# A change to a kernel

A Trainium2 kernel in raw Bass. Each change is traced through the code before it is run; then its result is given, and at the end why.

## The inputs

From the reference program:

~~~python
D_MODEL = 1024
BATCH = 1
SEQ = 256
DEPTH = 1
CTX_LEN = 256
GRID_W = 64
POOL_WINDOWS = (2, 4, 8, 16)
POOL_GROUPS = len(POOL_WINDOWS)
POOL_GROUP_DIM = 128
POOL_WIDTH = POOL_GROUPS * POOL_GROUP_DIM
GLA_HEADS = 4
GLA_DK = D_MODEL // 2
GLA_DV = D_MODEL
GLA_HK = GLA_DK // GLA_HEADS
GLA_HV = GLA_DV // GLA_HEADS
GLA_GATE_RANK = 16
GLA_GATE_NORMALIZER = 16.0
GLA_CHUNK = 64
N_BRANCHES = 2
IN_WIDTHS = (POOL_WIDTH, GLA_DK, GLA_DK, GLA_DV, GLA_DV, N_BRANCHES * D_MODEL, 2 * GLA_GATE_RANK)
IN_SPLITS = tuple(int(s) for s in np.cumsum(IN_WIDTHS)[:-1])
D_IN = int(sum(IN_WIDTHS))
N_GROUPS = 4
EXPERTS_PER_GROUP = 8
N_EXPERTS = N_GROUPS * EXPERTS_PER_GROUP
TOP_K_IN_GROUP = 2
D_EXPERT = D_MODEL // 2
MOD_CHUNKS = 6
EPS = 1e-6
DEPTH_2 = 2
CHUNK = 64
RMS_EPS = 1e-6
DN_WIDTH = D_MODEL // 2
DN_DHEAD = 128
DN_HEADS = DN_WIDTH // DN_DHEAD
DN_CONV = 4
SA_WIDTH = D_MODEL // 4
SA_DHEAD = 64
SA_HEADS = SA_WIDTH // SA_DHEAD
SA_DKV = SA_DHEAD
IDX_HEADS = 4
def setup_inputs(seed=0):
    out = dict(first_inputs(seed))
    for name, value in second_inputs(seed + 1).items():
        if name != "x":
            out[name + "_2"] = value
    return out
def setup_inputs(seed=0):
    import zlib
    import numpy as np
    out = dict(_drawn_inputs(seed))
    spreads = {}
    factors = {'router_grp_b': 8.0,
     'router_exp_b': 4.342,
     'hg_lb_2': 8.0,
     'hg_norm_2': 10.397,
     'gla_onorm_g': 2.914,
     'dn_norm_2': 5.892,
     'g_ffn_post_2': 3.044}
    for name, (base, spread) in spreads.items():
        noise = np.random.default_rng([zlib.crc32(name.encode()), seed]).standard_normal(out[name].shape)
        drawn = base * np.exp(spread * noise) if base else spread * noise
        out[name] = jnp.asarray(drawn.astype(out[name].dtype))
    for name, factor in factors.items():
        out[name] = (out[name] * factor).astype(out[name].dtype)
    return out
~~~

## The kernel

This version passes the check below. Parts that the changes do not touch are left out, as marked.

~~~python
from contextlib import ExitStack
import numpy as np
import concourse.bass as bass
from concourse import mybir
ALU = mybir.AluOpType
ACT = mybir.ActivationFunctionType
F32 = mybir.dt.float32
I32 = mybir.dt.int32
AX = mybir.AxisListType
P = 128
D = 1024
T = 256
KT = D // P
TT = T // P
CH = 64
# ... lines 16 to 21 left out
GRID_W = 64
ROWS = T // GRID_W
PADW = GRID_W + 16
# ... lines 25 to 31 left out
SLOTS = 64
FEW = 32
FIXED, LARGE = 8, 8
VISITS, GATHERS = 16, 12
# ... lines 36 to 67 left out
def constants():
    i = np.arange(P)
    r, c = i[:, None], i[None, :]
    same = (r // CH) == (c // CH)
    parts = {
        "ident": r == c,
        "ones": np.ones((P, P)),
        "eps": np.full((P, 1), EPS),
# ... lines 76 to 108 stand in the diff
        offs[k] = (at, v.shape[1])
        at += v.shape[1]
        arrs.append(v)
    return offs, np.ascontiguousarray(np.concatenate(arrs, 1))
# ... lines 113 to 116 left out
NA = sum(n for _, n in ROWS_A)
NB = sum(n for _, n in ROWS_B)
# ... lines 119 to 122 left out
    at = 0
# ... lines 124 to 128 left out
def build(nc, W, out):
    offs, _ = constants()
    ctx = ExitStack()
    with ctx:
        def sb(name, shape, dt=F32):
            return ctx.enter_context(nc.sbuf_tensor(name, shape, dt))
# ... lines 135 to 139 left out
        cst = sb("cst", [P, sum(n for _, n in offs.values())])
        def C(name):
            a, n = offs[name]
            return cst[:, a:a + n]
        ring = sb("ring", [P, 6, SLAB])
        colsA = sb("colsA", [P, NA])
        colsL = sb("colsL", [P, 2, LCOLS])
        logs = sb("logs", [P, 2, 8])
        lbc = sb("lbc", [P, 2, 4])
        mods = sb("mods", [P, 48, 2])
        ada = sb("ada", [P, 8, KT])
        small = sb("small", [P, 64])
        ARENA = 22100
        arena = sb("arena", [P, ARENA])
        xT = sb("xT", [P, KT, T])
        class Area:
            def __init__(self, view, size):
                self.view, self.size, self.at = view, size, 0
            def take(self, *dims):
                n = int(np.prod(dims))
                assert self.at + n <= self.size, (self.at, n, self.size)
# ... lines 161 to 168 left out
        PS = ctx.enter_context(nc.psum_tensor("PS", [P, 8, 512], F32))
# ... lines 170 to 175 left out
        router_in = sem("router_weights_in")
        consts_in = sem("consts_in")
# ... lines 178 to 180 left out
        ml = [sem(f"expert_in{i}") for i in range(6)]
# ... lines 182 to 184 left out
        psum_full = sem("psum_full")
# ... lines 186 to 188 left out
        def S(name):
            return sem(name)
        class Phase:
# ... lines 192 to 208 left out
            def read(self, eng, key):
                u, b, _ = self.at[(self.layer, key)]
                eng.wait_ge(psum_full, u)
                return b
            def place(self, key):
                return self.at[(self.layer, key)][1]
            def freed(self, eng, key):
                _, b, use = self.at[(self.layer, key)]
                eng.wait_ge(psum_free[b], use)
        ph1, ph2, ph3 = Phase(range(1, 8)), Phase(range(4, 8)), Phase([4, 5, 6, 7, 0, 1, 2, 3])
# ... lines 219 to 234 left out
        A1 = Area(arena, ARENA)
# ... lines 236 to 296 left out
        A2 = Area(arena, ARENA)
        h2T = A2.take(KT, T)
        h2n = A2.take(KT, T)
        h2t = A2.take(TT, D)
        hg = A2.take(KT, P)
        s1 = A2.take(512)
        hidt = A2.take(512)
        hid = A2.take(4, P)
        ytok = A2.take(D)
        PT = A2.take(T)
# ... lines 307 to 312 stand in the diff
        lg = A2.take(TT, N_GRP + N_EXP)
        m8 = [A2.take(TT, N_GRP) for _ in range(4)]
        m1 = [A2.take(TT) for _ in range(10)]
        mx1 = A2.take(4)
        rounds_i = A2.take(1).bitcast(I32)
        late_visit = A2.take(1).bitcast(I32)
        late_halves = A2.take(1).bitcast(I32)
        assert A2.at <= 11264
        spare_w1 = [arena[:, o:o + SLAB] for o in (11264, ARENA - SLAB)]
# ... lines 322 to 327 stand in the diff
        M3 = Area(arena[:, 16384:17408], 1024)
        key, place_of, by_place = (M3.take(N_EXP) for _ in range(3))
        expert_at = M3.take(N_EXP).bitcast(I32)
# ... lines 331 to 334 left out
        order_by = arena[:, 17408:17408 + 288].rearrange("p (r e) -> p r e", r=12)
        A3 = Area(arena, ARENA)
# ... lines 337 to 343 left out
        DT, MT, QK, Z = (A3.take(DNH, TT, CH) for _ in range(4))
        BT = [A3.take(DNH, TT, CH) for _ in range(2)]
        XI, XIT = (A3.take(DNH, TT, CH) for _ in range(2))
        Sd = [A3.take(DNH, P) for _ in range(3)]
        u_flat, wk_flat = (A3.take(DNH * T) for _ in range(2))
# ... lines 349 to 383 left out
        tok = sb("tok", [P, 144])
        TK = Area(tok, 144)
        ab = TK.take(TT, 8)
        beta, gt, zt, Gc, eGc, eRc, bG = (TK.take(TT, 4) for _ in range(7))
# ... lines 388 to 391 left out
        g2e, gmix = TK.take(KT), TK.take(KT)
# ... lines 393 to 397 left out
        part = A3.view[:, 16640:16640 + 1024].rearrange("p (n t i c) -> p n t i c", n=2, t=TT, i=2)
# ... lines 399 to 423 left out
        g2b = A3.view[:, 15360:15360 + KT * P].rearrange("p (k c) -> p k c", k=KT)
# ... lines 425 to 435 left out
        at = 0
# ... lines 437 to 477 left out
        for n, after in enumerate((("u", 0), ("gate", 0), ("gate", 1), ("gate", 2))):
# ... lines 479 to 521 left out
        for i, (_, _, parts) in enumerate(SL3):
# ... lines 523 to 530 left out
        def _(pe):
# ... lines 532 to 543 left out
            pe.wait_ge(consts_in, 16)
# ... lines 545 to 614 left out
            def v_product(bank, tokens, weights, first=False, end=False, waits=lambda t: None, ts=range(TT)):
# ... lines 616 to 648 left out
            pe.wait_ge(consts_in, 32)
# ... lines 650 to 758 left out
            def wo_unit(t, j, between=None):
                w = slab("wo", j)
                b = ph2.bank(pe, ("wo", t, j))
# ... lines 762 to 772 left out
            def route(t):
                pe.wait_ge(router_in, 64)
                b = ph2.bank(pe, ("route", t))
# ... lines 776 to 779 left out
            def h2_turned(t):
                for g in range(2):
                    b = ph2.bank(pe, ("h2t", t, g))
# ... lines 783 to 787 left out
            b_ms = ph2.bank(pe, ("ms2", 0))
            wo_unit(1, 0, lambda: h2_sums(b_ms, 0))
            route(0)
            wo_unit(1, 1)
            for j in range(2):
                last_unit1[where1[("wo", j)]] = ("wo", 1, j)
            h2_turned(0)
            h2_sums(ph2.bank(pe, ("ms2", 1)), 1)
# ... lines 796 to 801 left out
            route(1)
            h2_turned(1)
            b = ph2.bank(pe, "rank")
# ... lines 805 to 816 left out
            for _, key in list(ph2.at):
                ph2.freed(pe, key)
# ... lines 819 to 831 left out
            def expert_slab(s, k):
                return ring[:, s, :].rearrange("p (k n) -> p k n", k=k)
            def spare_slab(e, j):
                return (spare_w3 if j else spare_w1[e]).rearrange("p (k n) -> p k n", k=KT)
            def weights_turn(m):
                pe.wait_ge(S("selw_ready"), m)
                for t in range(TT):
# ... lines 839 to 845 stand in the diff
                for j in range(2):
# ... lines 847 to 852 stand in the diff
                            pe.wait_ge(ml[2], i * 8 + 8)
                        elif spare:
                            pe.wait_ge(wm[e], i * 8 + SPARE_BASE[e])
                        else:
                            pe.wait_ge(ml[e], i * 8 + 8)
                    if j and not first:
                        pe.wait_ge(S("pt_ready"), m - 1)
                    for k in range(KT):
# ... lines 861 to 868 stand in the diff
                    last.then_inc(w3_read if j else w1_read, 1)
                if not first:
                    pe.wait_ge(S("y_lo"), i - 1)
# ... lines 872 to 878 left out
                if not first:
# ... lines 880 to 885 left out
                for e in range(2):
                    pe.wait_ge(ml[4 + e], i * 16)
                if spare:
                    pe.wait_ge(early_half, loaded1[2] + 64)
                for n, f in [(n, f) for f in range(4) for n in range(2)] if first else [(n, f) for n in range(2) for f in range(4)]:
                    for e in range(2):
                        last = mm(PS[e * SLOTS:(e + 1) * SLOTS, 6 + n, :], hid[:, f, e * SLOTS:(e + 1) * SLOTS],
                                  expert_slab(4 + e, 4)[:, f, n * 512:(n + 1) * 512], start=(f == 0), stop=(f == 3))
                    if first and f == 1 and n:
# ... lines 895 to 897 left out
            def small_visit(i, m, h, more=True, late=None):
                few = lambda g, e: slice(g * SLOTS + e * FEW, g * SLOTS + (e + 1) * FEW)
# ... lines 900 to 902 left out
                for j in range(2):
                    for e in range(2):
                        if j and e:
                            pe.wait_ge(ml[3], i * 16)
                        elif j and h:
                            pe.wait_ge(wm[2], i * 8 + SPARE_W3_BASE)
                        elif j:
                            pe.wait_ge(ml[2], i * 8 + 8)
                        elif h:
                            pe.wait_ge(wm[e], i * 8 + SPARE_BASE[e])
                        else:
                            pe.wait_ge(ml[e], i * 8 + 8)
                        if j and h == 0 and e == 0:
                            pe.wait_ge(S("pt_ready"), m - 1)
                        w = spare_slab(e, j) if h and not (j and e) else expert_slab(2 * j + e, KT)
                        for k in range(KT):
                            for g in range(2):
                                last = mm(PS[few(g, e), 4 + j, 0:256], hg[:, k, few(h, e)], w[:, k, g * 256:(g + 1) * 256],
# ... lines 921 to 930 left out
                for f in range(4):
                    for g in range(2):
                        rows = slice(g * SLOTS, (g + 1) * SLOTS)
                        last = mm(PS[rows, 4, f * SLOTS:(f + 1) * SLOTS], hidt[:, f * SLOTS:(f + 1) * SLOTS],
# ... lines 935 to 946 left out
                for f in range(4):
                    if f == 0:
                        for e in range(2):
                            pe.wait_ge(ml[4 + e], i * 16)
                    elif f == 2 and late is not None:
                        pe.wait_ge(late_half, late)
                    for n in range(2):
                        for e in range(2):
                            last = mm(PS[few(1 - h if n else h, e), 6 + n, :], hid_few[:, f, e * FEW:(e + 1) * FEW],
                                      expert_slab(4 + e, 4)[:, f, n * 512:(n + 1) * 512], start=(f == 0), stop=(f == 3))
                        if f == 3:
                            last.then_inc(y_full if n else S("y_half"), 1)
            with pe.Fori(0, rounds) as r:
# ... lines 960 to 968 stand in the diff
                    small_visit(pe.snap(r * VISITS + q * 2 + 9), m, 0)
                    small_visit(pe.snap(r * VISITS + q * 2 + 10), m, 1)
                m9 = pe.snap(r * GATHERS + GATHERS)
                small_visit(pe.snap(r * VISITS + 15), m9, 0)
                i9 = pe.snap(r * VISITS + 16)
                pe.wait_ge(S("rounds_ready"), 2)
                late = pe.value_load(late_halves[0:1, 0:1], min_val=LATE_BASE + 64 - 32 * (T // FEW), max_val=LATE_BASE + 32)
                small_visit(i9, m9, 1, more=False, late=pe.snap(late + r * 32))
                pe.wait_ge(S("y_lo"), i9)
                pe.wait_ge(S("pt_ready"), m9)
                for f in range(KT):
                    if f == 4:
                        pe.wait_ge(S("y_hi"), i9)
                    last = scatter(f)
                    if f == 3:
                        last.then_inc(S("moe_lo"), 1)
                last.then_inc(S("scattered"), 1)
            pe.wait_ge(S("g2_ready"), 3)
            for t in range(TT):
                b = ph3.bank(pe, ("entry", t))
                for k in range(KT):
                    if k % 4 == 0:
                        pe.wait_ge(S("sq3"), 2 * t + k // 4 + 1)
                    last = mm(PS[:, b, 0:P], g2b[:, k, :], sc3[:, k, th(t)], start=(k == 0), stop=(k == KT - 1))
# ... lines 993 to 1004 left out
            def half_sums(b, n, t, count):
                for i in range(2):
                    pe.wait_ge(S("part_sums"), count + i)
                    last = mm(PS[:, b, n * P:(n + 1) * P], C("ones"), part[:, n, t, i, :], start=(i == 0), stop=(i == 1))
                last.then_inc(S("summed") if n else psum_full, 1)
            def turn(key, parts):
                b = ph3.bank(pe, key)
                for i, v in enumerate(parts):
                    last = nc.tensor.transpose(PS[:, b, i * P:(i + 1) * P], v, C("ident"))
                last.then_inc(psum_full, 1)
            for l in range(LAYERS):
# ... lines 1016 to 1076 left out
                if l == 0:
                    b = ph3.bank(pe, "x2_sums")
                    for t in range(TT):
                        for i in range(2):
                            pe.wait_ge(S("part_sums"), 2 * t + i + 1)
                            last = mm(PS[:, b, th(t)], C("ones"), part[:, 0, t, i, :], start=(i == 0), stop=(i == 1))
# ... lines 1083 to 1194 left out
                def half_of_cg(i):
                    w, _, c0 = fill[0]
# ... lines 1197 to 1305 left out
                def mixers(k):
                    if k == 6 and not waited:
                        pe.wait_ge(S("oc_ready"), due("oc_ready", 1))
                        waited.append(k)
# ... lines 1310 to 1484 left out
        def _(sp):
            early = offs["one"][0] + 1
            sp.dma_start(cst[:, 0:early], W["consts"][:, 0:early]).then_inc(consts_in, 16)
            for s, name in enumerate(("ctx", "x")):
                sp.dma_start(xraw[:, s, :, :], W[name][0].rearrange("(t p) d -> p t d", p=P)).then_inc(x_in, 16)
            def mod_slab(g, k):
                dst, arrived, _ = mod_place(g, k)
# ... lines 1492 to 1494 left out
            for i, (name, j, src) in enumerate(SL1):
                if i < 3:
                    sp.wait_ge(S("mod_read"), 2 * i + 2)
                else:
                    if i == 3:
                        sp.dma_start(cst[:, early:], W["consts"][:, early:]).then_inc(consts_in, 16)
# ... lines 1501 to 1518 left out
            sp.dma_start(rw[:, :, 0:N_GRP], W["router_grp_w"][0].rearrange("(k p) n -> p k n", p=P)).then_inc(router_in, 16)
            sp.dma_start(rw[:, :, N_GRP:], W["router_exp_w"][0].rearrange("(k p) n -> p k n", p=P)).then_inc(router_in, 16)
            sp.dma_start(rb[0:1, 0:N_GRP], W["router_grp_b"]).then_inc(router_in, 16)
            sp.dma_start(rb[0:1, N_GRP:], W["router_exp_b"]).then_inc(router_in, 16)
            def expert_weights(e):
                for name, s, o, k in (("moe_w1", 0, 0, KT), ("moe_w1", 1, 1, KT), ("moe_w3", 2, 0, KT),
                                      ("moe_w3", 3, 1, KT), ("moe_w2", 4, 0, 4), ("moe_w2", 5, 1, 4)):
                    yield s, W[name][0][bass.ds(e + o, 1)].rearrange("a (p k) n -> p (a k) n", p=P), k
            def fetch(s, src, k):
                sp.dma_start(ring[:, s, :].rearrange("p (k n) -> p k n", k=k), src).then_inc(ml[s], 16)
            def fetch_half(s, src, part, arrived):
                k = src.shape[1] // 2
                sp.dma_start(ring[:, s, part * 2048:(part + 1) * 2048].rearrange("p (k n) -> p k n", k=k),
                             src[:, part * k:(part + 1) * k, :]).then_inc(arrived, 16)
            def fetch_spare(e, src):
                sp.dma_start(spare_w1[e].rearrange("p (k n) -> p k n", k=KT), src).then_inc(wm[e], 16)
            first = {s: (src, k) for s, src, k in expert_weights(0)}
            second = {s: src for s, src, k in expert_weights(2)}
            fetch(4, *first[4])
            sp.wait_ge(S("mod_turned"), 3)
            fetch(5, *first[5])
            fetch_spare(0, second[0])
            ph1.read(sp, ("gbr", 1, 1))
            fetch(3, *first[3])
            for i in range(len(SL1) - 3, len(SL1)):
                (ph2 if last_unit1[i][0] == "wo" else ph1).read(sp, last_unit1[i])
                fetch(i % 3, *first[i % 3])
                if i == len(SL1) - 3:
                    sp.wait_ge(S("mixed_ready"), 4)
# ... lines 1548 to 1553 stand in the diff
            visits = sp.snap(rounds * PAIRS)
            def expert_pair(v):
                return [sp.value_load(expert_at[0:1, bass.ds((v % PAIRS) * 2 + e, 1)], min_val=0, max_val=N_EXP - 1)
                        for e in range(2)]
            def source(name, e):
                return W[name][0][bass.ds(e, 1)].rearrange("a (p k) n -> p (a k) n", p=P)
            def refill(v, spare, now, following):
                sp.wait_ge(w1_read, v)
                for e in range(2):
                    if spare:
                        fetch_spare(e, source("moe_w1", following[e]))
                    else:
                        fetch(e, source("moe_w1", following[e]), KT)
                sp.wait_ge(w3_read, v)
                fetch(3, source("moe_w3", now[1]), KT)
                second_matrix_to_come(spare, following)
                sp.wait_ge(y_full, v)
                for e in range(2):
                    fetch(4 + e, source("moe_w2", now[e]), 4)
            def second_matrix_to_come(spare, following):
                if spare:
                    fetch_spare_w3(source("moe_w3", following[0]))
                else:
                    fetch(2, source("moe_w3", following[0]), KT)
            def first_refill(now, following):
                sp.wait_ge(half_read, loaded1[0] + 1)
                for e in range(2):
                    fetch_half(e, source("moe_w1", following[e]), 0, early_half)
                sp.wait_ge(w1_read, 1)
# ... lines 1583 to 1589 stand in the diff
                    fetch_half(4 + e, source("moe_w2", now[e]), 0, early_half)
                sp.wait_ge(y_full, 1)
                for e in range(2):
                    fetch_half(4 + e, source("moe_w2", now[e]), 1, ml[4 + e])
            def late_refill(v, n, now, following):
                def first_matrix(e):
                    if n == 1:
                        fetch_spare(e, source("moe_w1", following[e]))
                    else:
                        fetch(e, source("moe_w1", following[e]), KT)
                sp.wait_ge(w3_read, v)
                fetch(3, source("moe_w3", now[1]), KT)
# ... lines 1602 to 1604 left out
                if n == 2:
                    for part in range(2):
                        for e in range(2):
                            fetch_half(4 + e, source("moe_w2", now[e]), part, late_half if part else ml[4 + e])
                    return
                for e in range(2):
                    fetch(4 + e, source("moe_w2", now[e]), 4)
# ... lines 1612 to 1615 left out
            sp.sem_inc(late_half, 32 * (T // FEW))
# ... lines 1617 to 1619 left out
            with sp.Fori(1, sp.snap(rounds * (PAIRS // 2) - 2)) as q:
                for n in range(2):
                    v = sp.snap(q * 2 + 1 + n)
                    refill(v, n == 1, expert_pair(v), expert_pair(sp.snap(q * 2 + 2 + n)))
            sp.wait_ge(S("rounds_ready"), 2)
            lv = sp.value_load(late_visit[0:1, 0:1], min_val=PAIRS - 3, max_val=T // FEW * PAIRS - 3)
            for n in range(3):
                v = sp.snap(lv + n)
                late_refill(v, n, expert_pair(v), expert_pair(sp.snap(lv + n + 1)) if n < 2 else None)
            for l in range(LAYERS):
                ph3.layer = l
                for i, (name, j, parts) in enumerate(SL3):
                    if l == 0 and i in (0, 2):
                        sp.wait_ge(w3_read if i else w1_read, visits)
                    if l or i >= 3:
                        before = (i - 3) % len(SL3)
                        ph3.layer = l - (i < 3)
                        if before in last_unit3:
                            ph3.read(sp, last_unit3[before])
                        elif SL3[before][0] == "up":
# ... lines 1640 to 1649 left out
                    for q, (wn, r0, r1, c0, c1, o) in enumerate(parts):
                        k, n = (r1 - r0) // P, c1 - c0
                        base = q * k * n if len(parts) > 1 else 0
# ... lines 1653 to 1658 stand in the diff
                sp.wait_ge(S("out_copied"), 3 + g)
                sp.dma_start(out_T[P:2 * P, 512 * g:512 * (g + 1)], outt[:, 1, 512 * g:512 * (g + 1)]).then_inc(out_done, 16)
            sp.wait_ge(out_done, 48)
        @block.scalar
        def _(act):
# ... lines 1664 to 1679 left out
            act.sem_inc(S("silu_c"), 1)
# ... lines 1681 to 1786 left out
            def h2_root_and_shift(t):
                b = ph2.read(act, ("ms2", t))
                rsqrt_mean(rstd2[:, th(t)], D, PS[:, b, 0:P], b, lambda e: ph2.freed(e, ("ms2", t))).then_inc(S("rstd2_ready"), 1)
# ... lines 1790 to 1811 left out
            def gathered_low(i):
                act.wait_ge(S("gathered"), act.snap(i * 2 - 1))
                A(hg[:, 0:4, :], PS[:, 6, :].rearrange("p (k s) -> p k s", k=4), ACT.Copy).then_inc(S("hg_lo"), 1)
            def visit(i, m):
                act.wait_ge(w1_read, i)
                A(s1, PS[:, 4, :], ACT.Silu).then_inc(S("s1_ready"), 1)
                gathered_low(m + 1)
                act.wait_ge(S("hid_turned"), i)
                A(hid.rearrange("p f s -> p (f s)"), PS[:, 4, :], ACT.Copy).then_inc(S("hid_ready"), 1)
                act.wait_ge(S("y_half"), i)
                A(ytok[:, 0:512], PS[:, 6, :], ACT.Copy).then_inc(S("y_lo"), 1)
# ... lines 1823 to 1856 left out
            for l in range(LAYERS):
# ... lines 1858 to 2055 left out
                for g in range(4):
                    if g == 3 and l + 1 == LAYERS:
# ... lines 2058 to 2060 left out
                        act.sem_inc(S("out_copied"), 1)
# ... lines 2062 to 2070 left out
        def _(dve):
# ... lines 2072 to 2085 left out
            V.tensor_tensor(hboth[:, :, T:2 * T], xT[:, :, :],
                            rstd[:, T:2 * T].unsqueeze(1).broadcast_to([P, KT, T]), ALU.mult).then_inc(S("normed"), 1)
            V.tensor_tensor(hboth[:, :, 0:T], hboth[:, :, 0:T],
                            rstd[:, 0:T].unsqueeze(1).broadcast_to([P, KT, T]), ALU.mult).then_inc(S("normed"), 1)
# ... lines 2090 to 2182 left out
            dve.wait_ge(consts_in, 32)
# ... lines 2184 to 2187 left out
                    link(V.tensor_tensor_scan(cum[:, d, h, :], C("reset"), la[:, d, h, :], 0.0, ALU.mult, ALU.add))
# ... lines 2189 to 2229 left out
                V.tensor_tensor(o2, both[:, 1], C("rev").unsqueeze(1).broadcast_to([P, TT, P]), ALU.mult)\
# ... lines 2231 to 2308 left out
            dve.sem_inc(S("og_ready"), 1)
# ... lines 2310 to 2334 left out
            def x1_half(t, j):
# ... lines 2336 to 2342 left out
                dve.sem_inc(S("x1_new"), 1)
# ... lines 2344 to 2382 left out
            dve.sem_inc(S("route_arg"), 1)
# ... lines 2384 to 2430 left out
            dve.sem_inc(S("scattered"), 1)
            across = lambda v: v.unsqueeze(1).broadcast_to([P, sorted_n, sorted_n])
            along = lambda v: v.unsqueeze(2).broadcast_to([P, sorted_n, sorted_n])
            def places(r):
                V.tensor_tensor(order_at, across(key[:, 0:sorted_n]), along(key[:, 0:sorted_n]), ALU.is_gt)\
                    .then_inc(S("rank_steps"), 1)
                dve.wait_ge(S("rank_steps"), dve.snap(r * 4 + 1))
                V.tensor_reduce(place_of[:, 0:sorted_n], order_at, AX.X, ALU.add).then_inc(S("rank_steps"), 1)
                dve.wait_ge(S("rank_steps"), dve.snap(r * 4 + 2))
# ... lines 2440 to 2448 left out
            def gathered_high(m):
                dve.wait_ge(S("gathered"), dve.snap(m * 2))
                V.tensor_copy(hg[:, 4:8, :], PS[:, 7, :].rearrange("p (k s) -> p k s", k=4)).then_inc(S("hg_hi"), 1)
# ... lines 2452 to 2477 left out
            def four(i0, m, following):
                rows = [slice(h * SLOTS, (h + 1) * SLOTS) for h in range(2)]
# ... lines 2480 to 2493 left out
            with dve.Fori(0, rounds) as r:
                m0 = dve.snap(r * GATHERS + 1)
# ... lines 2496 to 2498 left out
                with dve.Fori(0, FIXED // 2 - 1) as p:
                    pair(dve.snap(r * VISITS + p + 1), dve.snap(r * GATHERS + p + 1), bass.ds(p * 2 + 2, 2), masks, weigh)
                dve.wait_ge(S("routing"), 4)
                with dve.Fori(0, LARGE // 2) as p:
                    pair(dve.snap(r * VISITS + p + FIXED // 2), dve.snap(r * GATHERS + p + FIXED // 2),
                         bass.ds(p * 2 + FIXED, 2), masks, weigh)
                pair(dve.snap(r * VISITS + 8), dve.snap(r * GATHERS + 8), slice(first_few, first_few + 4),
                     masks_of_four, weigh_four)
                with dve.Fori(0, 3) as q:
                    four(dve.snap(r * VISITS + q * 2 + 9), dve.snap(r * GATHERS + q + 9), bass.ds(q * 4 + first_few + 4, 4))
                four(dve.snap(r * VISITS + 15), dve.snap(r * GATHERS + GATHERS), None)
                V.tensor_scalar(ranks_at[:, :, 0:first_few], ranks_at[:, :, 0:first_few], -float(SLOTS), None, ALU.add)\
# ... lines 2511 to 2513 left out
                dve.wait_ge(S("rank_steps"), dve.snap(r * 4 + 4))
                masks(slice(0, 2))
            dve.wait_ge(S("moe_lo"), rounds)
            for t in range(TT):
                for k in range(KT):
                    if t == 0 and k == 4:
                        dve.wait_ge(S("scattered"), dve.snap(rounds * GATHERS + 1))
# ... lines 2521 to 2526 left out
            for l in range(LAYERS):
# ... lines 2528 to 2533 left out
                if l == 0:
                    for t in range(TT):
                        dve.wait_ge(S("x2_new"), 2 * t + 2)
                        dve.wait_ge(S("rs0_ready"), t + 1)
                        for k in range(KT):
                            V.scalar_tensor_tensor(hT[:, k, th(t)], xT[:, k, th(t)], gmix[:, k:k + 1], rs[:, th(t)],
# ... lines 2540 to 2545 stand in the diff
                def step_sizes():
                    dve.wait_ge(S("dt_steps"), due("dt_steps", 3))
# ... lines 2548 to 2551 left out
                    per_head = lambda v, n: v.rearrange("p t h -> p h t").unsqueeze(3).broadcast_to([P, DNH, TT, n])
                    V.tensor_copy(gx, per_head(gt, P)).then_inc(S("gx_ready"), 1)
                    V.tensor_copy(bx, per_head(beta, CH)).then_inc(S("gx_ready"), 1)
                def conv(dsts, srcs, taps):
                    n = len(taps[0])
                    for d in range(n):
                        done = []
                        for dst, src, w in zip(dsts, srcs, taps):
                            if d == 0:
                                done.append(V.tensor_scalar(dst, src, w[-1], None, ALU.mult))
                            else:
                                done.append(V.scalar_tensor_tensor(dst[:, d:], src[:, 0:T - d], w[n - 1 - d], dst[:, d:],
# ... lines 2564 to 2574 left out
                def index_scores(t):
                    n = 0
                    for par in range(2):
                        ph3.freed(dve, ("is", t, par))
                        for i in range(2):
                            wcol = wi[:, t, 2 * i + par:2 * i + par + 1]
                            other = C("adm")[:, t * T:(t + 1) * T] if n == 0 else score[:, t, :]
# ... lines 2582 to 2604 left out
                dve.sem_inc(S("conv_ready"), 1)
# ... lines 2606 to 2610 left out
                dve.sem_inc(S("Gc_ready"), 1)
                for g in range(2):
                    b = ph3.read(dve, ("Gb", g))
                    for c in range(2):
                        r_ = slice(CH * c, CH * c + CH)
                        own = PS[r_, b, :].rearrange("p (i t c) -> p i t c", i=2, t=TT)[:, :, :, r_]
                        ins = V.tensor_tensor(DT[r_, 2 * g:2 * g + 2], own,
                                              Gc[r_, :, 2 * g:2 * g + 2].rearrange("p t h -> p h t").unsqueeze(3)
# ... lines 2619 to 2623 left out
                dve.sem_inc(S("conv_ready"), 1)
# ... lines 2625 to 2628 left out
                link(V.tensor_tensor(f4(DT), f4(DT), C("chunk_incl").unsqueeze(1).broadcast_to([P, 8, CH]), ALU.mult))
# ... lines 2630 to 2659 left out
                dve.sem_inc(S("MT_ready"), 1)
                conv_tile(2, "av", 1)
                dve.sem_inc(S("conv_ready"), 1)
# ... lines 2663 to 2671 left out
                for t in range(TT):
# ... lines 2673 to 2677 left out
                    dve.sem_inc(S("kvb_ready"), 1)
# ... lines 2679 to 2696 left out
                for t in range(TT):
# ... lines 2698 to 2701 left out
                    dve.sem_inc(S("kvb_ready"), 1)
# ... lines 2703 to 2723 left out
                    ins = V.tensor_tensor_scan(Bc[:, i, :], C("reset")[:, T:2 * T], cf[:, i, :], 0.0, ALU.mult, ALU.add)
# ... lines 2725 to 2737 left out
                def level_scores(lv, mask):
                    for par in range(2):
                        b = ph3.read(dve, ("hs", lv, par))
                        V.tensor_tensor((AT2 if lv else AT)[:, par].rearrange("p i t c -> p (i t) c"),
                                        PS[:, b, 0:4 * CH].rearrange("p (q c) -> p q c", q=4),
                                        C(mask).unsqueeze(1).broadcast_to([P, 4, CH]), ALU.mult).then_inc(psum_free[b], 1)
# ... lines 2744 to 2940 left out
                def whole(t):
                    for g in range(4):
# ... lines 2943 to 2947 left out
                        dve.sem_inc(S("first_copied"), 1)
# ... lines 2949 to 2961 left out
            for g in range(4):
                if g == 3:
# ... lines 2964 to 2966 left out
                    dve.sem_inc(S("out_copied"), 1)
# ... lines 2968 to 2972 left out
                dve.sem_inc(S("first_copied"), 1)
# ... lines 2974 to 2985 left out
        def _(pool):
# ... lines 2987 to 2992 left out
            ph1.freed(pool, "colsL")
            pool.wait_ge(S("mixed_ready"), 4)
            gf = colA("final_norm_g", 0, KT)
            link(nc.gpsimd.tensor_tensor(g2e, gf, gf, ALU.mult))
            nc.gpsimd.tensor_tensor(gmix, gf, colsL[:, 0, 0:KT], ALU.mult).then_inc(S("g2_ready"), 1)
            nc.gpsimd.tensor_scalar(g2e, g2e, EPS, None, ALU.add).then_inc(S("g2_ready"), 1)
            pool.wait_ge(S("g2_ready"), 2)
            ph2.read(pool, ("wo", 1, 1))
            nc.gpsimd.tensor_copy(g2b, g2e.unsqueeze(2).broadcast_to([P, KT, P])).then_inc(S("g2_ready"), 1)
            G = nc.gpsimd
            n = sorted_n
            across = lambda v: v.unsqueeze(1).broadcast_to([P, 12, n])
            pool.wait_ge(S("rounds_ready"), 4)
            def by_order(to, values):
                for r in (slice(0, 12), slice(12, 24)):
# ... lines 3008 to 3013 left out
            by_order(by_place[:, FIXED:], C("iota")[:, FIXED:N_EXP])
            G.tensor_copy(expert_at, by_place).then_inc(S("routing"), 1)
            for t in range(TT):
                by_order(ranks_at[:, t, FIXED:], ranks[:, t, FIXED:])
                by_order(weights_at[:, t, FIXED:], weights[:, t, FIXED:])
            pool.sem_inc(S("routing"), 1)
            for t in range(TT):
                for i in range(2):
                    pool.wait_ge(S("sq3"), 2 * t + i + 1)
                    link(nc.gpsimd.tensor_tensor(pairs_at, sc3[:, 4 * i:4 * i + 2, th(t)],
                                                 sc3[:, 4 * i + 2:4 * i + 4, th(t)], ALU.add))
                    link(nc.gpsimd.tensor_tensor(part[:, 0, t, i, :], pairs_at[:, 0], pairs_at[:, 1], ALU.add))
                    pool.sem_inc(S("part_sums"), 1)
            for l in range(LAYERS):
                ph3.layer = l
                for g in range(2):
                    ph3.freed(pool, ("Gb", g))
                pool.wait_ge(S("qk_normed"), due("qk_normed", 1))
# ... lines 3032 to 3037 stand in the diff
                            ph3.freed(pool, ("bb", g))
                        elif lv >= 2:
                            ph3.freed(pool, ("Z", lv - 2, g))
# ... lines 3041 to 3043 left out
                        nc.gpsimd.tensor_tensor(f4(BT[lv % 2][:, 2 * g:2 * g + 2]), f4(MT[:, 2 * g:2 * g + 2]),
                                                C(f"lv{lv}").unsqueeze(1).broadcast_to([P, 4, CH]), ALU.mult)\
# ... lines 3046 to 3079 left out
_INS = ['x', 'c', 'ctx', 'c_ctx', 'w_mod', 'b_mod', 'norm1_g', 'norm2_g', 'w_in', 'gla_a2_f', 'gla_ab_f', 'gla_a2_b',
        'gla_ab_b', 'gla_onorm_g', 'pool_w', 'pool_scale', 'w_pool_br', 'w_gla_br', 'w_o', 'router_grp_w',
        'router_grp_b', 'router_exp_w', 'router_exp_b', 'moe_w1', 'moe_w3', 'moe_w2', 'final_norm_g', 'w_in_2',
        'dn_conv_2', 'dn_a_log_2', 'dn_dt_bias_2', 'dn_norm_2', 'hg_lb_2', 'hg_norm_2', 'w_out_2', 'g_mix_pre_2',
        'g_mix_post_2', 'g_ffn_pre_2', 'g_ffn_post_2', 'ffn_w_up_2', 'ffn_conv_2', 'ffn_w_down_2']
def kernel(**inputs):
# ... lines 3086 to 3091 left out
    for name in _INS:
        a = _np.ascontiguousarray(inputs[name])
        arrays[f"in_{name}_dram"] = a
        handles[name] = nc.dram_tensor(f"in_{name}_dram", a.shape, _mybir.dt.from_np(a.dtype), kind="ExternalInput").ap()
    table = constants()[1]
    arrays["consts_dram"] = table
    handles["consts"] = nc.dram_tensor("consts_dram", table.shape, _mybir.dt.float32, kind="ExternalInput").ap()
# ... lines 3099 to 3102 left out
~~~

## The check

Each version is built for the chip and then run in the instruction-level simulator with its race detector on. The run must end, and the outputs must be finite and agree with the reference within bounds. A version can fail by a data race, a semaphore race, a deadlock, NaN or inf, wrong values, a read of memory that it has not written, or a refusal by the build. The simulator fills memory that was never written with NaN and refuses most reads of bytes that still belong to an earlier tile.

## Change 1, to the kernel above

~~~diff
--- before.py
+++ after.py
@@ -76,33 +76,33 @@
         "eps_squared": np.full((P, 1), EPS * EPS),
         "one": np.ones((P, 1)),
         "incl": same & (r <= c),
-        "rev": same & (r >= c),
         "blk": same,
         "before": r < c,
     }
     by_chunk = lambda m: np.tile(m[0:CH, 0:CH], (P // CH, 1))
-    for lv in range(6):
-        b = 1 << lv
-        parts[f"lv{lv}"] = by_chunk(((r // (2 * b)) == (c // (2 * b))) & ((r // b) % 2 == 0) & ((c // b) % 2 == 1))
-    parts["diag16"] = by_chunk(((r // 16) == (c // 16)) & (r <= c))
     parts["chunk_ident"] = by_chunk(r == c)
-    parts["chunk_incl"] = by_chunk(r <= c)
     parts["iota"] = np.broadcast_to(np.arange(SLOTS), (P, SLOTS))
     parts["desc"] = np.broadcast_to(N_EXP - np.arange(N_EXP), (P, N_EXP))
     parts["thr"] = np.broadcast_to(np.arange(8) * FEW, (P, 8))
+    parts["rev"] = same & (r >= c)
+    parts["fold"] = (r % 32) == (c % 32)
+    cnt = []
+    g = np.arange(GRID_W)
+    for w in (2, 4, 8, 16):
+        cnt.append(1.0 / (np.minimum(g + w // 2, GRID_W) - np.maximum(g - w // 2, 0)))
+    parts["rcnt"] = np.broadcast_to(np.concatenate(cnt), (P, 4 * GRID_W))
     t = np.arange(T)
     adm = []
     for tt in range(TT):
         q = (tt * P + i)[:, None] // CH
         adm.append(np.where(t[None, :] // CH <= q, 0.0, -BIG))
     parts["adm"] = np.concatenate(adm, 1)
-    cnt = []
-    g = np.arange(GRID_W)
-    for w in (2, 4, 8, 16):
-        cnt.append(1.0 / (np.minimum(g + w // 2, GRID_W) - np.maximum(g - w // 2, 0)))
-    parts["rcnt"] = np.broadcast_to(np.concatenate(cnt), (P, 4 * GRID_W))
+    for lv in range(6):
+        b = 1 << lv
+        parts[f"lv{lv}"] = by_chunk(((r // (2 * b)) == (c // (2 * b))) & ((r // b) % 2 == 0) & ((c // b) % 2 == 1))
+    parts["diag16"] = by_chunk(((r // 16) == (c // 16)) & (r <= c))
+    parts["chunk_incl"] = by_chunk(r <= c)
     parts["reset"] = np.broadcast_to(np.concatenate([t != 0, t % CH != 0]), (P, 2 * T))
-    parts["fold"] = (r % 32) == (c % 32)
     offs, arrs, at = {}, [], 0
     for k, v in parts.items():
         v = np.asarray(v, np.float32)
@@ -307,6 +307,7 @@
         hid_few = hid.rearrange("p f s -> p (f s)")[:, 0:4 * SLOTS].rearrange("p (f s) -> p f s", f=4)
         sel = A2.take(TT, 2, SLOTS)
         selw = A2.take(TT, 2, SLOTS)
+        router_at = A2.at
         rw = A2.take(KT, N_GRP + N_EXP)
         rb = A2.take(N_GRP + N_EXP)
         rstd2 = A2.take(T)
@@ -322,6 +323,11 @@
         M2 = Area(arena[:, 17408:ARENA - SLAB], ARENA - SLAB - 17408)
         m32 = [M2.take(TT, N_EXP) for _ in range(8)]
         ranks = M2.take(TT, N_EXP)
+        assert offs["reset"][0] + 512 - offs["rev"][0] == 4 * 512
+        lent = offs["rev"][0]
+        fourth_parts = [(arena[:, 15360:16384], 0, 2), (sb("lent", [P, 512]), 2, 1), (cst[:, lent:lent + 2048], 3, 4),
+                        (arena[:, router_at:router_at + 512], 7, 1)]
+        fourth_rows = [v[:, 512 * k:512 * (k + 1)] for v, _, n in fourth_parts for k in range(n)]
         weights = small[:, 0:TT * N_EXP].rearrange("p (t n) -> p t n", t=TT)
         part2 = hidt.rearrange("p (t i c) -> p t i c", t=TT, i=2)
         spare_w3 = arena[:, 0:SLAB]
@@ -839,7 +845,7 @@
                     last = nc.tensor.transpose(PS[:, 5, t * P:(t + 1) * P],
                                                selw[:, t].rearrange("p e s -> p (e s)"), C("ident"))
                 last.then_inc(S("pt_turned"), 1)
-            def visit(i, m, spare, first=False):
+            def visit(i, m, spare, first=False, lent=False):
                 pe.wait_ge(S("hg_lo"), m)
                 if not first:
                     pe.wait_ge(S("hg_hi"), m)
@@ -847,6 +853,8 @@
                     for e in range(2):
                         if j and e:
                             pe.wait_ge(ml[3], i * 16)
+                            if lent:
+                                pe.wait_ge(router_in, 64 + 16 * len(fourth_parts))
                         elif j and spare:
                             pe.wait_ge(wm[2], i * 8 + SPARE_W3_BASE)
                         elif j:
@@ -861,8 +869,9 @@
                         if first and not j and k == 4:
                             pe.wait_ge(S("hg_hi"), m)
                         for e in range(2):
-                            last = mm(PS[e * SLOTS:(e + 1) * SLOTS, 4 + j, :], hg[:, k, e * SLOTS:(e + 1) * SLOTS],
-                                      (spare_slab(e, j) if spare and not (j and e) else expert_slab(2 * j + e, KT))[:, k, :],
+                            w = (fourth_rows[k] if lent and j and e else
+                                 (spare_slab(e, j) if spare and not (j and e) else expert_slab(2 * j + e, KT))[:, k, :])
+                            last = mm(PS[e * SLOTS:(e + 1) * SLOTS, 4 + j, :], hg[:, k, e * SLOTS:(e + 1) * SLOTS], w,
                                       start=(k == 0), stop=(k == KT - 1))
                         if first and not j and k == KT // 2 - 1:
                             last.then_inc(half_read, 1)
@@ -960,9 +969,11 @@
                 i0, m0 = pe.snap(r * VISITS + 1), pe.snap(r * GATHERS + 1)
                 gather(m0)
                 visit(i0, m0, False, first=True)
-                with pe.Fori(0, 3) as p:
-                    visit(pe.snap(r * VISITS + p * 2 + 2), pe.snap(r * GATHERS + p * 2 + 2), True)
-                    visit(pe.snap(r * VISITS + p * 2 + 3), pe.snap(r * GATHERS + p * 2 + 3), False)
+                visit(pe.snap(r * VISITS + 2), pe.snap(r * GATHERS + 2), True, lent=True)
+                visit(pe.snap(r * VISITS + 3), pe.snap(r * GATHERS + 3), False)
+                with pe.Fori(0, 2) as p:
+                    visit(pe.snap(r * VISITS + p * 2 + 4), pe.snap(r * GATHERS + p * 2 + 4), True)
+                    visit(pe.snap(r * VISITS + p * 2 + 5), pe.snap(r * GATHERS + p * 2 + 5), False)
                 visit(pe.snap(r * VISITS + 8), pe.snap(r * GATHERS + 8), True)
                 with pe.Fori(0, 3) as q:
                     m = pe.snap(r * GATHERS + q + 9)
@@ -1548,6 +1559,14 @@
                     fetch_spare(1, second[1])
             def fetch_spare_w3(src):
                 sp.dma_start(spare_w3.rearrange("p (k n) -> p k n", k=KT), src).then_inc(wm[2], 16)
+            def fetch_fourth(part):
+                v, k, n = fourth_parts[part]
+                src = W["moe_w3"][0][3:4].rearrange("a (p k) n -> p (a k) n", p=P)
+                sp.dma_start(v.rearrange("p (k n) -> p k n", k=n), src[:, k:k + n]).then_inc(router_in, 16)
+            for part in range(3):
+                fetch_fourth(part)
+            ph2.read(sp, ("route", 1))
+            fetch_fourth(3)
             sp.wait_ge(S("rounds_ready"), 1)
             fetch_spare_w3({s: src for s, src, _ in expert_weights(2)}[2])
             rounds = sp.value_load(rounds_i[0:1, 0:1], min_val=1, max_val=T // FEW)
@@ -1583,7 +1602,7 @@
                 for e in range(2):
                     fetch_half(e, source("moe_w1", following[e]), 1, ml[e])
                 sp.wait_ge(w3_read, 1)
-                fetch(3, source("moe_w3", now[1]), KT)
+                sp.sem_inc(ml[3], 16)
                 second_matrix_to_come(False, following)
                 sp.wait_ge(half_read, loaded1[0] + 2)
                 for e in range(2):
@@ -1653,6 +1672,9 @@
                         dst = (ring[:, i % 3, 0:k * BW].rearrange("p (k n) -> p k n", k=k)[:, :, o:o + n] if name == "b" else
                                ring[:, i % 3, base:base + k * n].rearrange("p (k n) -> p k n", k=k))
                         sp.dma_start(dst, lw(wn, l, r0, r1, c0, c1)).then_inc(ll[i % 3], 16)
+                    if l == 0 and i == 2:
+                        back = offs["adm"][0]
+                        sp.dma_start(cst[:, back:], W["consts"][:, back:]).then_inc(consts_in, 16)
             sp.wait_ge(S("out_copied"), 2)
             sp.dma_start(out_T[0:P, :], outt[:, 0, :]).then_inc(out_done, 16)
             for g in range(2):
@@ -2540,6 +2562,8 @@
                                                    ALU.mult, ALU.mult).then_inc(S("h_ready3"), 1)
                 bc = lambda v: v.unsqueeze(1).broadcast_to([P, TT, 4])
                 ph3.freed(dve, "tk")
+                if l == 0:
+                    dve.wait_ge(consts_in, 48)
                 link(V.tensor_tensor(zt, ab[:, :, 4:8], bc(logs[:, l, 4:8]), ALU.add))
                 V.scalar_tensor_tensor(eRc, zt, -1.0, zt, ALU.mult, ALU.min).then_inc(S("zt_ready"), 1)
                 link(V.tensor_scalar(zt, zt, 0.0, None, ALU.max))
@@ -3032,6 +3056,8 @@
                 link(nc.gpsimd.tensor_copy(glast, eG[:, :, CH - 1:T:CH]))
                 nc.gpsimd.tensor_tensor(eG, eG, cs[:, 0:4, :], ALU.mult).then_inc(S("qdec_ready"), 1)
                 pool.wait_ge(S("MT_ready"), due("MT_ready", 1))
+                if l == 0:
+                    pool.wait_ge(consts_in, 48)
                 for lv in range(6):
                     for g in range(2):
                         if lv == 1:
~~~

### Trace

1. Hunks in order.
   - constants(): the columns are reordered, ending rev, fold, rcnt, adm, lv0-5, diag16, chunk_incl, reset.
   - A2: `router_at` is recorded before rw, rb and rstd2.
   - `fourth_parts` names four homes for one moe_w3 matrix: arena 15360:16384, a new sbuf tensor "lent" [P,512], cst columns from rev for 2048, and arena router_at for 512.
   - visit(): gains `lent`, a wait on router_in for 128, and `fourth_rows[k]` as an operand.
   - PE loop: visits 2 and 3 are peeled and the Fori goes from 3 trips to 2.
   - SP: `fetch_fourth` for parts 0-2, then part 3 after ("route",1).
   - first_refill: the slot 3 fetch becomes `sem_inc(ml[3], 16)`.
   - Phase 3: cst from adm onward is reloaded (consts_in to 48). DVE and Pool wait for 48.

2. Column sum. rev 128, fold 128, rcnt 256, adm 512, lv 6 x 64 = 384, diag16 64, chunk_incl 64, reset 512: total 2048. The assert holds. `early` still ends at "one", which did not move.

3. Weight rows. Part 0 holds k 0-1, part 1 k 2, part 2 k 3-6, part 3 k 7. `fourth_rows` concatenates 2+1+4+1 = 8 entries in k order, each [P,512]. The source view "(p k) n" matches the ordinary fetch, and expert 3 is the odd expert of the second pair. The first 8 sorted places are FIXED, so the constant index `3:4` fits visit 2 of every round.

4. Loop counts. Visits in one round were 1, then 2..7 by three trips, then 8. Now they are 1, 2, 3, then p=0: 4,5 and p=1: 6,7, then 8. The gather numbers match. Even visits remain `spare`.

5. ml[3]. Visit 1 needs 16, from the initial fetch. Visit 2 needs 32: SP adds 16 after `sp.wait_ge(w3_read, 1)`, and PE has passed ml[3]>=16 by then, so no DMA increment is pending. The next fetch on slot 3 brings 48 for visit 3. In a second round, visit 18 reads `fourth_rows` while the ordinary refill still loads slot 3. That copy is redundant, and its count keeps the series whole.

6. Question: can `pe.wait_ge(router_in, 64)` in route() be met by the new DMAs? Four router DMAs give 64 and part 0 would add 16. SP issues part 0 only after `ph2.read(sp, last_unit1[i])` over the last slabs, whose table holds ("wo",1,j). PE issues wo_unit(1,1) after route(0) has passed the 64 wait. With ("wo",1,1) among those reads, all four router DMAs are complete before part 0 is issued. The 128 wait then needs all eight DMAs. Closed.

7. The router area. rw takes 8 x 36 = 288, rb 36, rstd2 256, so 512 columns cover rw, rb and rstd2 columns 0-187. Part 3 is issued after `ph2.read(sp, ("route", 1))`, behind every router matmul. Whether every rstd2 reader precedes route(1) depends on left-out lines.

8. cst. Parts 0-2 follow `sp.wait_ge(S("mixed_ready"), 4)`. The printed early users of rev and reset are in the GLA section. The users of fold are left out. The reload at l == 0, i == 2 follows `sp.wait_ge(w3_read if i else w1_read, visits)`, with i = 2 choosing w3_read, so PE has finished with the borrowed columns. DVE waits for 48 ahead of its adm, chunk_incl and reset uses, and Pool before lv. rev, fold and rcnt are not restored. No printed phase 3 line reads them.

9. Arena 15360:16384. Who else holds it? SLAB is 4096 (two halves of 2048), so spare_w1[0] is 11264:15360 and M3 starts at 16384. The gap is exactly 1024 columns. But an unchanged line says `g2b = A3.view[:, 15360:15360 + KT * P]`. With `A3 = Area(arena, ARENA)` and `self.view = view`, g2b is arena 15360:16384, the very same bytes.

10. When is g2b written? Pool runs `ph2.read(pool, ("wo", 1, 1))` and then `nc.gpsimd.tensor_copy(g2b, ...)`, incrementing g2_ready to 3. This comes before Pool waits for rounds_ready 4, so before the MoE loop. PE reads g2b only after the rounds, at `mm(PS[:, b, 0:P], g2b[:, k, :], ...)` behind g2_ready >= 3.

11. Is Pool's write ordered with part 0's DMA? SP's printed waits before it are ph1/ph2 reads and mixed_ready 4; none is g2_ready. Pool waits for g2_ready 2, mixed_ready 4 and the wo(1,1) product, never router_in. Both become ready at about the same point, from PE's product, and neither waits for the other. The left-out lines 1548-1549 precede `fetch_spare(1, second[1])`, and could hold a wait for another slab's bytes. The diff touches neither Pool's copy into g2b nor g2b's address.

12. Consequences on either schedule. If the copy lands last, visit 2 multiplies k = 0 and 1 by g2e instead of weights. If the DMA lands last, the entry sums use weights for g2b. PE's visit 2 waits on router_in but not on g2_ready, so its read is also unordered with Pool's write. Even an unseen SP wait for g2_ready would leave g2b destroyed at "entry". No ordering of one writer before the other saves both readers, since g2b is not written again after the MoE loop in the printed code.

13. Space. "lent" adds 2048 bytes per partition. Arena 88400, ring 98304, xT 8192 and cst about 11.4 KB give some 206 KB of the roughly 212992 usable bytes. With mods, ada, small, tok and lent it is near 210 KB, but the widths of colsA, colsL and unseen tensors are not printed, so the total cannot be formed. Build refusal stays possible, unsupported.

14. Weighing. The new storage for rows 0 and 1 shares all its 1024 columns with g2b, and both writes happen in the window before the rounds with no semaphore between Pool's copy and SP's DMA. The race detector should meet this write-write conflict before any output is compared. Wrong values would follow if an unseen wait ordered the two. The forecast is a data race on arena 15360:16384.

Verdict before the run: it fails with a data race (chance of passing: 5 in 100).

### Result

The version failed with a data race.

~~~text
RaceCondition: Single-core race (core 0)
WRITE(arena) without proper synchronization with prior op WRITE(arena) which is Pool instruction #45, but this WRITE is only synchronized with Pool instructions through #4. The current op is SDMA packets on HWDGE queue of SP (qSPDynamicHW) engines 0,1,2,3,4,5,6,7,8,9,10,11,12,13,14,15 (#52 on engine 0).
Prior Instruction I-11988 :  PL TensorCopy wait:S[psum_full]>=98 out=[dt.float32@arena_set+15360:[[22100, 128], [1, 1024]]] in=[dt.float32@tok_set+120:[[144, 128], [1, 8], [0, 128]]]  update:S[g2_ready]++1
Current Instruction I-7363 :  SP DMACopy out=[dt.float32@arena_set+15360:[[22100, 128], [1, 1024]]] in=[dt.float32@in_moe_w3_dram_set+1572864:[[4096, 128], [1, 1024]]] queue=qSPDynamicHW mode=Copy oob_is_err=True cce_op=AluOpType.bypass single_packet=False ant_dge_precooked=True  update:S[router_weights_in]+=16
~~~

## Trying a fix

Steps 9 to 12 found it. Pool instruction #45 copies g2e into `g2b`, arena 15360:16384, and SP's #52 loads part 0 there, knowing Pool only through #4. The repair must write `g2b` after the last round's use of part 0; DVE already waits for `moe_lo`.

~~~diff
--- before.py
+++ after.py
@@ -2537,4 +2537,6 @@
                 masks(slice(0, 2))
             dve.wait_ge(S("moe_lo"), rounds)
+            dve.wait_ge(S("g2_ready"), 2)
+            V.tensor_copy(g2b, g2e.unsqueeze(2).broadcast_to([P, KT, P])).then_inc(S("g2_ready"), 1)
             for t in range(TT):
                 for k in range(KT):
@@ -3023,5 +3025,4 @@
             pool.wait_ge(S("g2_ready"), 2)
             ph2.read(pool, ("wo", 1, 1))
-            nc.gpsimd.tensor_copy(g2b, g2e.unsqueeze(2).broadcast_to([P, KT, P])).then_inc(S("g2_ready"), 1)
             G = nc.gpsimd
             n = sorted_n
~~~

The last `moe_lo` follows every PE read of part 0, and PE has waited for router_in 128, so DVE's copy is ordered after both the DMA and its readers. The wait for `g2_ready` 2 covers g2e, and the third increment still precedes PE's entry sums. No space is added. Left are the early uses of the lent constants and of rstd2, which rest on left-out lines, and a hidden `g2_ready` wait. Passing is more likely than not. Chance of passing: 77 in 100.

The patched version passed the check.

The run confirms that the two uses of the columns no longer clash: the columns are still shared, now one use after the other. The patched version was not run on a chip. The patch cures the fault and keeps the lending; the copy now comes after the rounds. The sentence that the repair "must write `g2b` after the last round's use of part 0" holds only while both keep these columns; a separate home for either would also end the conflict, if the space allows. Pool's wait for `g2_ready` 2 and its `("wo", 1, 1)` read stay, no longer needed for a copy. "SP's #52" should read packet #52 on engine 0 of SP's queue.

## Why change 1 failed

A loan of bytes is safe only if each new writer is ordered after the earlier writers and their readers, and no later reader needs the contents that the loan destroys, unless they are written again before it reads them. `g2b` is written once and read at "entry", after the rounds, so while it shares these columns its copy must come after visit 2's reads in the last round. Before the change no printed expert-weight DMA wrote those columns, which let the early copy stand.

A chip could be harmed. The code leaves both writers and both readers on one region, and the DMA page of the Trainium skill gives the completion semaphore as the ordering a kernel author has. Whichever write lands last, one reader can get the other's data. Chip behaviour was not run.

The trace in hindsight. The forecast was right. Steps 9 and 11 decided it. Step 10's "so before the MoE loop" is false as an order: the copy only precedes Pool's own `rounds_ready` wait, and no printed wait holds PE's first visits for it; step 12 states this correctly, and step 14's "both writes happen in the window before the rounds" repeats the error for the copy. Step 12's last claim, that no ordering of one writer before the other saves both readers, is too broad: with the DMA first, visit 2's reads next and the single copy after them, both readers are served, and the patched version makes that order. Step 11's "SP's printed waits before it are ph1/ph2 reads and mixed_ready 4" is incomplete: `mod_read` and `S("mod_turned"), 3` are also printed, though neither orders Pool's copy. Step 11 is also false in calling lines 1548-1549 left out: the diff prints them, line 1548 is `fetch_spare(1, second[1])` itself, and the line before it is the wait for `mixed_ready`, so no hidden wait stands there. The message rules out a wait elsewhere that would order SP after Pool's copy. The program was built and ran, so step 13's space doubt is closed. Step 7's `rstd2` readers and step 8's early readers of the lent constants rest on left-out lines; the unchanged lending passed in the patched version.

To carry over. When a change lends an apparently free arena range to a DMA, search every view over that arena, whether it is taken from an area or set at a fixed offset. Check that the writers are ordered with each other and with the readers, and that the old contents are not needed after the loan or are written again before they are read.
